# A change to a kernel

A Trainium2 kernel in Tile. Each change is traced through the code before it is run; then its result is given, and at the end why.

## The inputs

From the reference program:

~~~python
D_MODEL = 1024
BATCH = 1
SEQ = 512
DEPTH = 2
N_MIXERS = 2
N_A = (DEPTH + N_MIXERS - 1) // N_MIXERS
N_B = DEPTH // N_MIXERS
RWKV_HEAD = 64
RWKV_HEADS = D_MODEL // RWKV_HEAD
D_DECAY_LORA = max(32, int(round(1.8 * D_MODEL ** 0.5 / 32)) * 32)
D_AAA_LORA = max(32, int(round(1.8 * D_MODEL ** 0.5 / 32)) * 32)
D_MV_LORA = max(32, int(round(1.3 * D_MODEL ** 0.5 / 32)) * 32)
D_GATE_LORA = max(32, int(round(0.6 * D_MODEL ** 0.8 / 32)) * 32)
GN_EPS = RWKV_HEAD * 1e-5
ATT_HEADS = 16
ATT_HEAD_DIM = D_MODEL // ATT_HEADS
KV_LATENT = 128
IDX_HEADS = 8
IDX_DIM = 64
TOPK_MAX = 256
TOPK_DIV = 4
Q_BLOCK = 128
DSA_PROJ = ATT_HEADS * ATT_HEAD_DIM + KV_LATENT + IDX_HEADS * IDX_DIM + IDX_DIM + IDX_HEADS
REL_BUCKETS = 32
REL_MAX_DIST = 128
FFN_HIDDEN = -(-8 * D_MODEL // (3 * 256)) * 256
DEEPNORM_ALPHA = (2 * DEPTH) ** 0.25
DEEPNORM_BETA = (8 * DEPTH) ** -0.25
LN_EPS = 1e-5
DEPTH_2 = 1
D_CONV = D_MODEL // 2
CONV_WIDTH = 31
M_INNER = D_MODEL // 2
def setup_inputs(seed=0):
    out = dict(first_inputs(seed))
    for name, value in second_inputs(seed + 1).items():
        if name != "x":
            out[name + "_2"] = value
    return out
def setup_inputs(seed=0):
    import zlib
    import numpy as np
    out = dict(_drawn_inputs(seed))
    spreads = {}
    factors = {'rwkv_w1': 8.0,
     'rwkv_w2': 8.0,
     'rwkv_a1': 4.34,
     'rwkv_a2': 4.394,
     'rwkv_k_k': 8.0,
     'rwkv_k_a': 5.073,
     'rwkv_lnx_g': 8.0,
     'rwkv_lnx_b': 7.549,
     'dsa_kv_norm': 8.0,
     'b_ada_2': 3.035,
     'g_norm1_2': 8.0,
     'conv_dw_b_2': 8.0,
     'conv_ln_g_2': 8.0,
     'conv_ln_b_2': 8.0,
     'qk_conv_b_2': 8.0,
     'm_norm_g_2': 8.0,
     'g_norm2_2': 4.995,
     'b_rg_2': 8.0,
     'b_re_2': 7.502,
     'g_final_2': 2.756}
    for name, (base, spread) in spreads.items():
        noise = np.random.default_rng([zlib.crc32(name.encode()), seed]).standard_normal(out[name].shape)
        drawn = base * np.exp(spread * noise) if base else spread * noise
        out[name] = __import__('jax').numpy.asarray(drawn.astype(out[name].dtype))
    for name, factor in factors.items():
        out[name] = (out[name] * factor).astype(out[name].dtype)
    return out
~~~

## The kernel

This version passes the check below. Parts that the changes do not touch are left out, as marked.

~~~python
import math
import numpy as np
import concourse.bass as bass
import concourse.tile as tile
from contextlib import ExitStack
from concourse import mybir
F32 = mybir.dt.float32
F32R = mybir.dt.float32r
BF16 = mybir.dt.bfloat16
I32 = mybir.dt.int32
AF = mybir.ActivationFunctionType
OP = mybir.AluOpType
# ... lines 13 to 15 left out
T, D = 512, 1024
KT = D // 128
TT = T // 128
ALPHA = 4 ** 0.25
LN_EPS = 1e-5
RAW = 4
# ... lines 22 to 33 left out
    A = {k: np.asarray(v) for k, v in inp.items()}
# ... lines 35 to 119 left out
def build(tc, I, O, stop=None):
    nc = tc.nc
    V, S, G, PE, SP = nc.vector, nc.scalar, nc.gpsimd, nc.tensor, nc.sync
# ... lines 123 to 126 left out
    cst = st.enter_context(tc.tile_pool(name="cst", bufs=1))
# ... lines 128 to 131 left out
    def ps(tag="B", bufs=4):
        return psA.tile([128, 512], F32, tag=tag, bufs=bufs, name="ps" + tag)
    ident = cst.tile([128, 128], F32, name="ident")
# ... lines 135 to 146 left out
    def ada(i, blks):
        steps = [(b, k) for b in blks for k in range(KT)]
        with tc.tile_pool(name="ada", bufs=1, side="right") as P:
            ws = []
            adar = P.tile([128, 256], F32, name="adar2")
            V.memset(adar, 0.0)
            def load():
                ws.append(P.tile([128, D], F32, tag="adaw", bufs=16, name="adaw"))
# ... lines 155 to 162 left out
                    p = ps("A")
# ... lines 164 to 169 left out
                    p2 = ps("A")
# ... lines 171 to 176 left out
    def ada_steps(todo):
        steps = [(i, b, h, k) for i, b in todo for h in range(2) for k in range(KT)]
        ws = []
        def load():
            i, b, h, k = steps[len(ws)]
            ws.append((E.xp or adap).tile([128, 512], F32, tag="adaw", bufs=3, name="adaw"))
            SP.dma_start(ws[-1], I[f"ada_w{i}"][128 * k:128 * k + 128, D * b + 512 * h:D * b + 512 * h + 512])
        for _ in range(2):
# ... lines 185 to 188 left out
            p = ps("A")
# ... lines 190 to 200 left out
        last = None
        for n, (i, b, h, k) in enumerate(steps):
# ... lines 203 to 206 left out
                acc = (E.xp or adap).tile([128, 512], F32, tag="adac", bufs=2, name="adac")
# ... lines 208 to 215 left out
            if k == KT - 1:
                last = i, b, h, acc
            yield 1
        finish(*last)
    E = Ctx()
    E.xp = E.wx = None
    E.pool, E.raws = {}, []
    E.modd = modd
# ... lines 224 to 226 left out
        for _ in range(n):
# ... lines 228 to 232 left out
        E.M.late = late
# ... lines 234 to 254 left out
    def more_weights(n=7):
        P = tc.tile_pool(name="wx", bufs=1)
        p = P.__enter__()
        first = [1]
# ... lines 259 to 263 left out
        E.wx = parts
# ... lines 265 to 281 left out
    def first_products(srcs, le=V):
        ws = [wchunk(x, E.xp, le=le) for x in srcs]
        os = [ps("A") for _ in srcs]
        for t in range(2):
            ts = slice(256 * t, 256 * t + 256)
# ... lines 287 to 293 left out
    def ln_stats(i):
        mv = E.xp.tile([128, 4], F32, tag=f"mv{i}", bufs=1, name="mv")
        V.bn_aggr(mv[:, 0:2], E.s6[i])
        V.tensor_scalar(mv[:, 1:2], mv[:, 1:2], LN_EPS, None, OP.add)
        E.pool[0] = G.tensor_tensor(mv[:, 2:3], mv[:, 1:2], mhalf, OP.pow)
        V.tensor_scalar(mv[:, 3:4], mv[:, 0:1], mv[:, 2:3], -1.0, OP.mult, OP.mult)
        return mv
    mhalf = cst.tile([128, 1], F32, name="mhalf")
    V.memset(mhalf, -0.5)
    def open_main():
# ... lines 304 to 306 left out
        E.xp = st.enter_context(tc.tile_pool(name="main", bufs=1, side="right"))
        E.hp = st.enter_context(tc.tile_pool(name="resid", bufs=1, side="right"))
        E.res = new_res()
        E.hh_close = st.enter_context(ExitStack())
        hp = E.hh_close.enter_context(tc.tile_pool(name="feat", bufs=1, side="right"))
        E.hh = hp.tile([128, KT, T], F32R, name="hh")
        E.hl = hp.tile([128, KT, T], F32R, name="hl")
    def new_res():
        return [E.hp.tile([128, 1032], F32, tag=f"res{i}", bufs=1, name=f"res{i}")[:, 0:D] for i in range(TT)]
    def rows(idx, scale, q=S):
        E.arow = E.xp.tile([128, D], F32, tag="arow", bufs=1, name="arow")
        E.brow = E.xp.tile([128, D], F32, tag="brow", bufs=1, name="brow")
# ... lines 319 to 322 left out
    def out_proj(lhs, nk, wname, gt, finish, last=3, stats=True, begun=None, parts=None):
# ... lines 324 to 326 left out
        after = []
# ... lines 328 to 334 left out
        for n in range(2):
            ns = slice(512 * n, 512 * n + 512)
            acc = [ps("A") for _ in range(TT)]
            def prods(i, ch, w):
                ts = slice(128 * i, 128 * i + 128)
# ... lines 340 to 367 left out
    def to_feat(i, xn, Ac, Bc, parts=True):
        ts = slice(128 * i, 128 * i + 128)
        hs = []
        for q in range(2):
            h = E.xp.tile([128, 4, 128], F32, tag="adac", bufs=2, name="hf")
            ks = slice(4 * q, 4 * q + 4)
            o = ps("B")
# ... lines 375 to 390 left out
        return [E.xp.tile([128, 512], F32, tag="adaw", bufs=3, name="xn") for _ in range(2)]
# ... lines 392 to 401 left out
    def post_ln(i, Ac, Bc):
        mv = ln_stats(i)
# ... lines 404 to 412 left out
    def post_rms(i, Ac, Bc, keep=None):
        ss = E.xp.tile([128, 4], F32, tag=f"mv{i}", bufs=1, name="ss")
# ... lines 415 to 424 left out
    def ln_rms(i, Ac, Bc):
        mv = ln_stats(i)
# ... lines 427 to 435 left out
    def ffn(i, idx, ab, early):
        with tc.tile_pool(name="ffn", bufs=1) as P:
            ah = P.tile([128, 22, T], F32R, name="ah")
            al = P.tile([128, 22, T], F32R, name="al")
            hs = [(E.hh[:, k], E.hl[:, k]) for k in range(KT)]
# ... lines 441 to 445 left out
                    p = ps("B")
# ... lines 447 to 481 left out
def dsa(E):
    tc, nc, I, cst = E.tc, E.nc, E.I, E.cst
    V, S, G, PE, SP, ps, col, tap = E.V, E.S, E.G, E.PE, E.SP, E.ps, E.col, E.tap
    mm3, split, wchunk, ident, xp = E.mm3, E.split, E.wchunk, E.ident, E.xp
    MK = -3.0e38
    WIDE = 2
    hs = [(E.hh[:, k], E.hl[:, k]) for k in range(KT)]
    with tc.tile_pool(name="dsa", bufs=1) as P:
# ... lines 490 to 492 left out
            o = ps("B")
# ... lines 494 to 506 left out
        o = ps("B")
# ... lines 508 to 511 left out
        SP.dma_start(rbd, bass.AP(tensor=rb.tensor, offset=rb.offset + 127, ap=[rb.ap[0], [-1, 128], [1, 256]]))
# ... lines 513 to 519 left out
        o = ps("B")
# ... lines 521 to 535 left out
            o = ps("A")
# ... lines 537 to 546 left out
            o = ps("A")
# ... lines 548 to 560 left out
                o = ps("B")
# ... lines 562 to 579 left out
        def select(n):
            with tc.issue_after(E.lo.ins):
                for _ in range(n):
# ... lines 583 to 596 left out
        def tok(i):
            return slice(128 * i, 128 * i + 128)
        def latent_q(n):
            i, g = steps[n]
            o = ps("A")
# ... lines 602 to 606 left out
            if i < WIDE:
                ql = qls[n] = P.tile([128, 4, 128], F32, tag="ql", bufs=5, name="ql")
                S.activation(ql, ov, AF.Copy, scale=0.125)
                return
            qls[n] = [P.tile([128, 4, 128], F32, tag="ql", bufs=5, name="ql" + x).bitcast(F32R) for x in "hl"]
            S.activation(qls[n][0], ov, AF.Copy, scale=0.125)
            V.scalar_tensor_tensor(qls[n][1], ov, 0.125, qls[n][0].bitcast(F32), OP.mult, OP.subtract)
        def attend(n):
# ... lines 615 to 624 left out
            for u in range(4):
                o = ps("B")
# ... lines 627 to 637 left out
                S.activation(p[:, :k], p[:, :k], AF.Exp, bias=m[:, 2:3], accum_out=m[:, 3:4])
                V.reciprocal(m[:, 3:4], m[:, 3:4])
                if u in (3,):
                    S.activation(p[:, :k], p[:, :k], AF.Copy, scale=m[:, 3:4])
                else:
                    (G if u in () else V).tensor_scalar(p[:, :k], p[:, :k], m[:, 3:4], None, OP.mult)
                prs[n].append(p)
                yield 1
        def gathered(n):
# ... lines 647 to 649 left out
            ols.setdefault(i, []).append(ol)
            oO = ps("A")
            pT = None
            for s in range(i + 1):
                oT = ps("B")
                for u in range(4):
                    PE.transpose(oT[:, 128 * u:128 * u + 128], pr[u][:, 128 * s:128 * s + 128], ident)
# ... lines 657 to 662 left out
            S.activation(ol, oO.rearrange("p (a b) -> p a b", b=128), AF.Copy, scale=col("kvn"))
# ... lines 664 to 666 left out
                o = ps("A")
# ... lines 668 to 682 left out
        for _ in attend(0):
# ... lines 684 to 703 left out
    E.out_proj(lambda k: (E.hh[:, k], E.hl[:, k]), 8, "dsa_wo", gt, lambda t: E.post_ln(t, Ac, Bc), last=4)
# ... lines 705 to 707 left out
def mixer(E):
    tc, nc, I, cst = E.tc, E.nc, E.I, E.cst
    V, S, G, PE, SP, ps, col, tap = E.V, E.S, E.G, E.PE, E.SP, E.ps, E.col, E.tap
    mm3, split, wchunk, ident, xp = E.mm3, E.split, E.wchunk, E.ident, E.xp
    hs = [(E.hh[:, k], E.hl[:, k]) for k in range(KT)]
    xd = E.dram.tile([TT, 128, D], F32, name="xd")
    for i in range(TT):
        SP.dma_start(xd[i], E.res[i])
    with ExitStack() as s0:
# ... lines 717 to 721 left out
        def proj(m=128):
            wh, wl = weights()
            o = ps("B")
            mm3(o[:m], [((wh[:, 128 * k:128 * k + m], wl[:, 128 * k:128 * k + m]), hs[k]) for k in range(KT)])
# ... lines 726 to 731 left out
        r4 = [E.hp.tile([128, 1032], F32, tag=f"res{i}", bufs=1, name=f"vo{i}") for i in range(TT)]
# ... lines 733 to 754 left out
        def glu(j):
# ... lines 756 to 763 left out
            ups.append(up)
# ... lines 765 to 770 left out
        def taps(n):
            with tc.issue_after(E.lo.ins):
                for _ in range(n):
                    next(conv, 0)
        def values():
            for n in range(2):
                acc = [ps("A") for _ in range(TT)]
                for ch in range(4):
                    wh, wl = weights()
                    for u in range(2):
                        k = 2 * ch + u
                        us = slice(512 * u, 512 * u + 512)
                        for i in range(TT):
                            ts = slice(128 * i, 128 * i + 128)
                            PE.matmul(acc[i], hs[k][0][:, ts], wh[:, us], start=k == 0, stop=False)
                            PE.matmul(acc[i], hs[k][0][:, ts], wl[:, us], start=False, stop=False)
                            PE.matmul(acc[i], hs[k][1][:, ts], wh[:, us], start=False, stop=k == KT - 1)
# ... lines 788 to 801 left out
        def short(j):
# ... lines 803 to 807 left out
            S.activation(a, up[:, 0:T], AF.Copy, scale=qw[:, j, 0:1])
# ... lines 809 to 811 left out
            if j < 4:
                S.activation(qk[:, j], qk[:, j], AF.Copy, scale=128 ** -0.5)
        def gates(P):
# ... lines 815 to 840 left out
            for c in range(TT):
                ts = slice(128 * c, 128 * c + 128)
                V.tensor_tensor_scan(Gm[:, ts], ga[0:4, ts], ga[0:4, ts], mp[:, c:c + 1], OP.max, OP.max)
# ... lines 844 to 860 left out
            for c in range(TT):
                V.tensor_scalar(scd[:, c], ident[0:4, 0:4], sc4[:, c:c + 1], None, OP.mult)
            yield 1
            o = ps("B")
            PE.matmul(o[:, 0:16], ones[0:4], scd.rearrange("p c h -> p (c h)"), start=True, stop=True)
            S.copy(scb, o[:, 0:16])
            o = ps("B")
            for c in range(TT):
                PE.transpose(o[:, 128 * c:128 * c + 128], ga[:, 128 * c:128 * c + 128], ident)
# ... lines 870 to 874 left out
        with tc.tile_pool(name="mx1", bufs=1) as P1:
            gt = gates(P1)
            next(gt)
            for _ in values():
                taps(6)
            for j in short_order:
                short(j)
                taps(2)
                if j == 2:
                    for _ in gt:
                        pass
        P2 = s0.enter_context(tc.tile_pool(name="mx2", bufs=1))
        sel = P2.tile([4, 4, 128], F32, name="sel")
        V.tensor_copy(sel, ident[0:4, 0:4, None].to_broadcast([4, 4, 128]))
# ... lines 889 to 892 left out
        def tok(c):
            return slice(128 * c, 128 * c + 128)
        def scores(c):
            ts = tok(c)
            o = ps("B")
            PE.matmul(o, ident, upm, start=True, stop=False)
            for h in range(4):
                PE.matmul(o[:, 128 * h:128 * h + 128], sel[:, h], Gm[:, ts], start=False, stop=h == 3)
# ... lines 901 to 904 left out
            o = ps("B")
            for h in range(4):
                PE.matmul(o[:, 128 * h:128 * h + 128], qk[:, 4 + h, ts], qk[:, h, ts], start=True, stop=True)
            V.tensor_tensor(ex, v4(o), ex, OP.mult)
        def state(c):
            ts = tok(c)
            ex = exs[c]
            hx = hxs[c] = P2.tile([128, 4, 129], F32, tag="hx", bufs=2, name="hx")
            for p in range(2):
                oi = ps("A")
# ... lines 915 to 920 left out
                on = ps("A")
                for e in range(2):
                    PE.matmul(on[:, 129 * e:129 * e + 129], qk[:, 2 * p + e, ts], C[:, 2 * p + e], start=True, stop=True)
                for e in range(2):
                    h = 2 * p + e
                    S.activation(hx[:, h], on[:, 129 * e:129 * e + 129], AF.Copy, scale=gc[:, c, 32 + h:33 + h])
                V.tensor_tensor(hx[:, 2 * p:2 * p + 2], iv, hx[:, 2 * p:2 * p + 2], OP.add)
            if c < TT - 1:
                o = ps("B")
                for h in range(4):
                    PE.transpose(o[:, 128 * h:128 * h + 128], qk[:, 4 + h, ts], ident)
# ... lines 932 to 937 left out
                    on = ps("A")
# ... lines 939 to 952 left out
            mv = P2.tile([128, 4, 2], F32, tag="mv4", bufs=2, name="mv4")
            rsd = P2.tile([128, 4], F32, tag="rsd", bufs=2, name="rsd")
            for h in range(4):
                V.tensor_scalar(hx[:, h, 0:128], hx[:, h, 0:128], dn[:, h:h + 1], None, OP.mult)
                V.bn_stats(st6[:, h], hx[:, h, 0:128])
                V.bn_aggr(mv[:, h], st6[:, h])
            G.tensor_scalar(rsd, mv[:, :, 1], LN_EPS, 1.0, OP.add, OP.mult)
            G.tensor_tensor(rsd, rsd, E.mhalf.to_broadcast([128, 4]), OP.pow)
            hm = exs[c] = P2.tile([128, 4, 128], F32, tag="ex", bufs=2, name="hm")
            for h in range(4):
                V.tensor_scalar(hm[:, h], hx[:, h, 0:128], mv[:, h, 0:1], rsd[:, h:h + 1], OP.subtract, OP.mult)
            V.tensor_tensor(hm, hm, v4(og[c]), OP.mult)
        def turned(c):
            ts = tok(c)
            o = ps("B")
            for h in range(4):
                PE.transpose(o[:, 128 * h:128 * h + 128], exs[c][:, h], ident)
            S.copy(mh[:, :, ts], v4(o))
            V.tensor_tensor(ml[:, :, ts], v4(o), mh[:, :, ts].bitcast(F32), OP.subtract)
# ... lines 972 to 977 left out
        for c in range(1, TT):
            scores(c)
            gate_a(2 * c - 1)
            turned(c - 1)
# ... lines 982 to 984 left out
        turned(3)
        u4 = [E.hp.tile([128, 1032], F32, tag=f"res{i}", bufs=1, name=f"u{i}")[:, 0:1024].bitcast(F32R) for i in range(4)]
        us = [(u[:, 0:512], u[:, 512:1024]) for u in u4]
        def conv_norm():
            o = ps("B")
# ... lines 990 to 994 left out
            for j in range(4):
                sq.append(P.tile([128, T + 30], F32, tag="up", bufs=4, name="sq")[:, 0:T])
                S.activation(sq[j], yc[j], AF.Square)
            yield 1
            o = ps("B")
# ... lines 1000 to 1012 left out
                o = ps("B")
# ... lines 1014 to 1026 left out
        E.res = E.new_res()
        for i in range(TT):
            SP.dma_start(E.res[i], xd[i])
        ms = [(mh[:, k], ml[:, k]) for k in range(4)]
        for b in range(4):
            for j, o in fm4(b, ms):
                V.scalar_tensor_tensor(sgb[:, j], sgb[:, j], 1.0, o, OP.add, OP.mult)
                V.tensor_tensor(sgb[:, j], sgb[:, j], sga[:, j], OP.add)
                S.activation(E.hh[:, j], sgb[:, j], AF.Copy, scale=0.5)
# ... lines 1036 to 1040 left out
        E.moe_in(lambda keep: E.out_proj(lambda k: (E.hh[:, k], E.hl[:, k]), 8, "mx_wo", gt,
                                         lambda t: E.post_rms(t, Ac, Bc, keep), last=4, stats=False, parts=E.M.room))
SLOTS = 64
FIRST = 3
BIG = 4
SMALL = 14
ROOM = 7
def moe_prepare(E):
    tc, nc, I, cst = E.tc, E.nc, E.I, E.cst
    V, S, G, PE, SP, ps, col, tap = E.V, E.S, E.G, E.PE, E.SP, E.ps, E.col, E.tap
    xp, ident = E.xp, E.ident
    P = E.moe_pool = E.st.enter_context(tc.tile_pool(name="moe", bufs=1))
    M = E.M = Ctx()
    M.blocks = -(-T // SLOTS)
# ... lines 1055 to 1064 left out
    G.iota(it128, pattern=[[1, 128]], base=0, channel_multiplier=0, allow_small_or_imprecise_dtypes=True)
    M.it = it128
    it64 = P.tile([128, 2, 64], F32, name="it64")
    G.iota(it64, pattern=[[0, 2], [1, 64]], base=0, channel_multiplier=0, allow_small_or_imprecise_dtypes=True)
# ... lines 1069 to 1071 left out
    G.iota(idi, pattern=[[0, 2], [256, TT], [1, 2]], base=1, channel_multiplier=2)
# ... lines 1073 to 1086 left out
    M.ws = P.tile([128, TT, 2, 96], BF16, name="ws")
# ... lines 1088 to 1096 left out
    def places(b):
        eqs = []
        for i in range(TT):
# ... lines 1100 to 1103 left out
            eqs.append(eq)
# ... lines 1105 to 1118 left out
    def shares(eqs, sw):
        o = ps("B")
        table(eqs, M.ws, o[:, 0:96])
        S.copy(sw, o[:, 64:96])
        for q in (1, 0):
            V.tensor_tensor(sw, sw, o[:, 32 * q:32 * q + 32], OP.add)
    M.table, M.shares = table, shares
    M.places, M.entries = places, entries
    def room():
        t = P.tile([128, 2048], F32, tag="mraw", bufs=ROOM, name="mraw").bitcast(F32R)
        return t[:, 0:1024], t[:, 1024:2048]
    M.room = room
    def keep(i, xn, h):
        t = xp.tile([128, D], F32, tag="raw", bufs=RAW, name="htok")
        for q in range(2):
            f = slice(512 * q, 512 * q + 512)
# ... lines 1135 to 1137 left out
        o = ps("B")
# ... lines 1139 to 1142 left out
        o = ps("B")
        PE.transpose(o[:, 0:36], l0[0:36], ident[0:36, 0:36])
# ... lines 1145 to 1153 left out
    def first(hot, x, m, n):
# ... lines 1155 to 1159 left out
        V.tensor_tensor(hot, e, each(j, n), OP.is_equal)
    def route():
        V.tensor_reduce(m[:, 0], lg[:, :, 0:4], AX.X, OP.max)
        gh = w(4, "gh")
        first(gh, lg[:, :, 0:4], m[:, 0], 4)
# ... lines 1165 to 1168 left out
        first(M.oh[:, :, 0], le, m[:, 1], 32)
# ... lines 1170 to 1172 left out
        first(M.oh[:, :, 1], l2, m[:, 2], 32)
# ... lines 1174 to 1176 left out
        o = ps("B")
# ... lines 1178 to 1184 left out
        M.tab = ps("B")
        M.eqs = places(0)
        table(M.eqs, M.ids, M.tab[:, 0:64])
    def weights():
# ... lines 1189 to 1208 left out
        for q in range(3):
            V.tensor_copy(h, r)
            V.tensor_tensor(M.ws[:, :, :, 32 * q:32 * q + 32], M.oh, h[:, :, :, None].to_broadcast([128, TT, 2, 32]), OP.mult)
            if q < 2:
                V.tensor_tensor(r, r, h, OP.subtract)
        shares(M.eqs, M.sw)
    return keep
def moe(E):
    tc, nc, I, cst = E.tc, E.nc, E.I, E.cst
    V, S, G, PE, SP, ps, col, tap = E.V, E.S, E.G, E.PE, E.SP, E.ps, E.col, E.tap
    xp, ident, P, M = E.xp, E.ident, E.moe_pool, E.M
# ... lines 1220 to 1223 left out
    e32 = slice(0, 32)
    cnt = ps("B")
# ... lines 1226 to 1233 left out
    V.tensor_tensor(sc[:, 1], rows, ident[e32, e32], OP.mult)
# ... lines 1235 to 1241 left out
    G.iota(ec, pattern=[[0, 128]], base=0, channel_multiplier=1, allow_small_or_imprecise_dtypes=True)
    V.tensor_scalar(sc[:, 3], ident[e32, e32], sv[:, 1:2], None, OP.mult)
    o = ps("B")
# ... lines 1245 to 1254 left out
    def ranked(x, name, dt):
        o = ps("B")
        PE.transpose(o[0:32, 0:128], x, ident)
# ... lines 1258 to 1268 left out
    gf = xp.tile([128, D], F32, tag="arow", bufs=1, name="gf")
    S.dma_start(gf, I["rows"][26:27].to_broadcast([128, D]))
    def chunk(src):
        p, n = wbuf[chunk.n % len(wbuf)]
        chunk.n += 1
        t = p.tile([128, 2048], F32, tag="mraw", bufs=n, name="mraw")
# ... lines 1275 to 1277 left out
    def gather(tok, w):
        xg = xp.tile([128, D], F32, tag="raw", bufs=RAW, name="xg")
        with tc.issue_after(M.gathered[1].ins) if len(M.gathered) > 1 else ExitStack():
            G.memset(xg[0:w], 0.0)
        M.gathered.append(G.indirect_dma_start(out=xg[0:w], out_offset=None, in_=M.hd,
                                               in_offset=bass.IndirectOffsetOnAxis(ap=tok[0:w], axis=0), bounds_check=T - 1, oob_is_err=False))
        return xg, w
    def turned(xg, w):
        o = ps("B")
        for k in range(KT):
            PE.transpose(o[:, w * k:w * k + w], xg[0:w, 128 * k:128 * k + 128], ident[0:w, 0:w])
        x = xp.tile([128, D], F32R, tag="whi", bufs=3, name="xT").bitcast(F32)[:, 0:KT * w].rearrange("p (k t) -> p k t", t=w)
        S.copy(x, o[:, 0:KT * w].rearrange("p (k t) -> p k t", t=w))
        return x, w
    def tiles(w):
        n = 8 * w
        return [(j, slice(w * j, w * j + w), n * j, n) for j in range(128 // w)]
    def inner(wi, xs, jobs=()):
        os = [ps("A") for _ in xs]
        for c in range(4):
            wt = chunk(wi(c))
            for (x, w), o in zip(xs, os):
                for kk in range(2):
                    k = 2 * c + kk
                    for j, r, f, n in tiles(w):
                        PE.matmul(o[r, 0:n], x[:, k], wt[:, 1024 * kk + f:1024 * kk + f + n], start=k == 0, stop=k == KT - 1, tile_position=(0, w * j))
            if c < len(jobs):
                jobs[c]()
        a = xp.tile([128, 512], F32, tag="ptmp", bufs=2, name="ptmp")
        av = []
        for b, (o, (_, w)) in enumerate(zip(os, xs)):
            t = a[64 * b:64 * b + 64, 0:8 * w]
            S.activation(t, o[0:64, 0:8 * w], AF.Silu)
# ... lines 1311 to 1317 stand in the diff
            m = w // 16
            for u in range(m):
                PE.transpose(o[:, 64 * u:64 * u + 64], a[:, 128 * u:128 * u + 128], i)
            aTs.append(P.tile([128, 4, 64], F32, tag="aT", bufs=2, name="aT")[:, :, 0:w])
            S.copy(aTs[-1].rearrange("p (h u) t -> p u h t", u=m), o[:, 0:4 * w].rearrange("p (u h t) -> p u h t", u=m, t=w))
        oys = [ps("A") for _ in av]
        for c in range(2):
            wt = chunk(wd(c))
            for aT, oy, (_, w, _) in zip(aTs, oys, av):
                for u in range(2):
                    for n in range(2):
                        f = 1024 * u + 512 * n
# ... lines 1330 to 1335 stand in the diff
            V.scalar_tensor_tensor(y, oy, sw, gt, OP.mult, OP.mult)
            t = xp.tile([128, D], F32R, tag="wlo", bufs=3, name="ys")
            yh, yl = t[:, 0:512], t[:, 512:1024]
            S.copy(yh, y)
            V.tensor_tensor(yl, y, yh.bitcast(F32), OP.subtract)
            ys.append((yh, yl))
        return ys
    def overflow():
        o = P.tile([128, 32], F32, name="cnts")
        V.tensor_copy(o, cnt[:, 0:32])
        ex = P.tile([128, 32], F32, name="ex")
        t = P.tile([128, 32], F32, name="ex2")
        V.tensor_scalar(ex, o, 0.5, None, OP.is_gt)
        for b in range(1, T // 32):
            V.scalar_tensor_tensor(ex, o, 32 * b + 0.5, ex, OP.is_gt, OP.add)
# ... lines 1351 to 1355 left out
        G.iota(pc, pattern=[[0, 1]], base=0, channel_multiplier=1, allow_small_or_imprecise_dtypes=True)
# ... lines 1357 to 1375 left out
        for b in (1, 0, *range(2, M.blocks)):
            if b:
                eqs = M.places(b)
                o = ps("B")
                M.table(eqs, M.ids, o[:, 0:64])
                n = M.entries(o)
                sw = P.tile([128, 32], F32, tag="swb", bufs=2, name="swb")
                M.shares(eqs, sw)
            else:
                n, sw = sl, M.sw
            r = slice(2 * b, 2 * b + 2)
            S.dma_start(M.stab[r].rearrange("q p e -> (q p) e"), n[0:64])
            S.dma_start(M.swd[r].rearrange("q p e -> (q p) e"), sw[0:64])
            yield br
    def column(e, r):
        q = slice(r, r + 1) if isinstance(r, int) else bass.ds(r, 1)
        s2 = P.tile([128, 1], I32, tag="s2", bufs=2, name="s2")
        t2 = P.tile([128, 1], I32, tag="t2", bufs=BIG, name="t2")
        w2 = P.tile([128, 1], F32, tag="w2", bufs=BIG, name="w2")
        for j in range(4):
            for d, m in ((s2, M.stab), (w2, M.swd)):
                SP.dma_start(d[32 * j:32 * j + 32], m[q, :, bass.ds(e, 1)].rearrange("r p e -> p (r e)"))
        V.tensor_scalar(t2, s2, 1, None, OP.logical_shift_right)
        return t2, w2
    def matrices(e):
# ... lines 1401 to 1440 stand in the diff
    wbuf = [(P, ROOM)] * ROOM + [(P2, 4)] * 4
    over = overflow()
    xg = [gather(tk[:, 0:1], 64)], [gather(tk[:, 1:2], 64)]
    xs = [turned(*xg[0][0])]
    gt = P.tile([128, 512], F32, name="gt2")
    gb = xp.tile([128, D], F32, tag="raw", bufs=RAW, name="gb2")[:, 0:512]
    for h in range(2):
        f, r = slice(512 * h, 512 * h + 512), slice(64 * h, 64 * h + 64)
        S.dma_start(gt[r], E.modd[2][5:6, f].to_broadcast([64, 512]))
        S.dma_start(gb[r], I["rows"][25:26, f].to_broadcast([64, 512]))
    G.tensor_tensor(gt, gt, gb, OP.add)
    it = xp.tile([128, T], F32, tag="adaw", bufs=3, name="it")
    G.iota(it, pattern=[[1, T]], base=0, channel_multiplier=0, allow_small_or_imprecise_dtypes=True)
    M.sw = P.tile([128, 32], F32, name="sw0")
    swr = []
    big, middle, small = (list(x) for x in (range(FIRST, FIRST + BIG), range(FIRST + BIG, 32 - SMALL), range(32 - SMALL, 32)))
    ranks = list(range(FIRST)) + [small.pop() for _ in range(3)]
    while big or middle:
        for x in (big, middle, small, middle, small, middle):
            if x and (x is not small or len(x) > 2):
                ranks.append(x.pop())
    ranks += small
    def block(r):
        if r < FIRST:
            return [(lambda c, n=n: I["moe_" + n][r, c]) for n in ("gu", "down")], [(tk[:, r:r + 1], 64)], lambda: [M.sw[:, r:r + 1]]
        e = number(er[0:1, r:r + 1])
        ts, ws = [(tkr[:, r:r + 1], 32 if r >= 32 - SMALL else 64)], []
        if r < FIRST + BIG:
            t2, w2 = column(e, 2)
            ts.append((t2, 32))
            ws.append(w2)
        return matrices(e), ts, lambda: [swr[0][:, r:r + 1]] + ws
# ... lines 1473 to 1500 stand in the diff
                    if not hs:
# ... lines 1502 to 1515 stand in the diff
    nb = nc.values_load(br[0:1, 2:3], min_val=0, max_val=31)
    with tc.For_i(0, nb) as b:
        e = number(br[0:1, bass.ds(3 * b, 1)])
        t2, w2 = column(e, number(br[0:1, bass.ds(3 * b + 1, 1)], T // 32 - 1))
        wi, wd = matrices(e)
        y = outer(wd, inner(wi, [turned(*gather(t2, 32))]), [w2])[0]
        h = hot(t2)
        for i in range(TT):
            added(i, [(y, h)])
            final(i, P.tile([128, 2048], F32, tag="mraw", bufs=ROOM, name="yy"))
def rwkv(E):
    tc, nc, I, cst = E.tc, E.nc, E.I, E.cst
    V, S, G, PE, SP, ps, col, tap = E.V, E.S, E.G, E.PE, E.SP, E.ps, E.col, E.tap
    mm3, split, wchunk = E.mm3, E.split, E.wchunk
# ... lines 1530 to 1555 left out
    with tc.tile_pool(name="rw1", bufs=1) as P1:
# ... lines 1557 to 1565 left out
        def shifted(p, k):
            t = P1.tile([128, T], F32, tag="xs", bufs=5, name="xs")
            V.scalar_tensor_tensor(t, xx[:, k], col("mu", 8 * p + k), hx[:, k, 1:], OP.mult, OP.add)
            return t
        def shifted_parts(p):
            hl = []
            for k in range(KT):
# ... lines 1573 to 1576 left out
                hl.append((h, l))
            return hl
        with rwl:
            pw = ps("A")
            pg = ps("A")
            pg2 = ps("A")
            for k in range(KT):
                S.activation(hx[:, k, 1:], hx[:, k, 1:], AF.Identity, scale=A1[:, k:k + 1], bias=E.mcol[0][:, k:k + 1])
                (G if k % 2 else V).tensor_tensor(xx[:, k], hx[:, k, :T], hx[:, k, 1:], OP.subtract)
                xw, xa, xg = shifted(3, k), shifted(4, k), shifted(5, k)
# ... lines 1587 to 1589 left out
                PE.matmul(pg, l1[:, k, 128:256], xg, **f)
                PE.matmul(pg2[0:32], l1[:, k, 256:288], xg, **f)
# ... lines 1592 to 1605 left out
        G.tensor_copy(selT, E.ident[0:16, 0:16, None].to_broadcast([16, 16, 64]))
        rn = P1.tile([16, T], F32, name="rn")
        ss = ps("A")
        def squares(j, sq):
            for i in range(TT):
                PE.matmul(ss[:, 16 * i:16 * i + 16], sq[:, 128 * i:128 * i + 128], sel[:, j], start=j == 0 and i == 0,
                          stop=j == 7 and i == TT - 1)
        def normal(j):
            o = ps("B")
# ... lines 1615 to 1620 left out
        for p in (1, 0):
            hl = shifted_parts(p)
            for j in range(8):
                wh, wl = weights(I["w_rkv"][p, j], j % 2)
                o = ps("B")
                mm3(o, [((wh[:, 128 * k:128 * k + 128], wl[:, 128 * k:128 * k + 128]), hl[k]) for k in range(KT)])
                S.copy((R, K)[p][:, j], o)
                if p == 1:
                    sq = P1.tile([128, T], F32, tag="xs", bufs=5, name="sq")
                    S.activation(sq, o, AF.Square, scale=col("k_k", j))
# ... lines 1631 to 1633 left out
                elif j == 0:
                    squares(7, sqp)
                    rt = P1.tile([128, T], F32, tag="xs", bufs=5, name="rt")[:, 0:64]
                    S.activation(rt, ss[:, 0:64], AF.Sqrt)
                    V.tensor_scalar(rt, rt, 1e-12, None, OP.max)
                    V.reciprocal(rt, rt)
                    o = ps("B")
                    for i in range(TT):
                        PE.transpose(o[0:16, 128 * i:128 * i + 128], rt[:, 16 * i:16 * i + 16], E.ident)
# ... lines 1643 to 1649 left out
    P2 = s0b.enter_context(tc.tile_pool(name="rw2", bufs=1))
    B = P2.tile([128, 8, T], F32, name="B")
# ... lines 1652 to 1658 left out
    def tok(c):
        return slice(128 * c, 128 * c + 128)
# ... lines 1661 to 1663 left out
    def substitution(b):
        Dg = P4.tile([128, 32, 32], F32, tag="Dg", bufs=1, name="Dg")
        for q in range(16):
            bs = slice(32 * (q % 4), 32 * (q % 4) + 32)
# ... lines 1668 to 1683 left out
    def steps(b, n, after=None):
# ... lines 1685 to 1689 left out
    def values(n, w):
        q, a = n // 2, n % 2
        if a == 0:
            acc[:] = [ps("A"), ps("A")]
        for u in range(4):
            k = 4 * a + u
            us = slice(256 * u, 256 * u + 256)
            for i in range(TT):
                o, ts = acc[i // 2][:, 256 * (i % 2):256 * (i % 2) + 256], slice(128 * i, 128 * i + 128)
                f = k == 0 and i % 2 == 0
                PE.matmul(o, hl[k][0][:, ts], w[0][:, us], start=f, stop=False)
                PE.matmul(o, hl[k][0][:, ts], w[1][:, us], start=False, stop=False)
                PE.matmul(o, hl[k][1][:, ts], w[0][:, us], start=False, stop=k == KT - 1 and i % 2 == 1)
# ... lines 1703 to 1705 left out
    with tc.tile_pool(name="rw3", bufs=1) as P3:
# ... lines 1707 to 1710 left out
        def tt(tag, bufs=2):
# ... lines 1712 to 1714 left out
        def prep(j):
            js = slice(128 * j, 128 * j + 128)
            o = []
            for q in (slice(0, 64), slice(64, 128)):
                o.append(ps("B"))
                for i, (a, b) in enumerate(((wah, lr), (wah, lrl), (wal, lr))):
                    PE.matmul(o[-1], a[q, js], b[q], start=i == 0, stop=i == 2)
            sw, aj = (Vt[:, i, T * (j % 2):T * (j % 2) + T] for i in range(2))
            S.activation(sw, o[0], AF.Tanh, scale=0.5, bias=w0h[:, j:j + 1])
            S.activation(sw, sw, AF.Copy, scale=0.5, bias=0.5)
# ... lines 1725 to 1728 left out
            V.tensor_tensor_scan(C, rm, sw, 0.0, OP.mult, OP.add)
# ... lines 1730 to 1732 left out
            for u, f in enumerate((kap, -kap)):
                S.activation(cb[:, u], CC[:, j, :, 0], AF.Copy, scale=f)
# ... lines 1735 to 1745 left out
            o = ps("B")
# ... lines 1747 to 1757 left out
        def pairs(j):
            o = [ps("B"), ps("B")]
            for c in range(4):
                for e in range(2):
                    f = slice(64 * e, 64 * e + 64)
# ... lines 1763 to 1780 left out
        S.activation(PA, PA, AF.Exp, scale=-kap)
# ... lines 1782 to 1796 left out
    def merges(b):
        AT = PM.tile([128, 4, 8, 128], F32, tag="AT", bufs=1, name="AT")
        SP.dma_start(AT, atd[b])
        def prods(w, jobs):
            os = [ps("B") for _ in jobs]
            for h in range(8):
                for o, (out, inp, f) in zip(os, jobs):
                    PE.matmul(o[out, w * h:w * h + w], *f(h), start=True, stop=True, tile_position=(inp.start, out.start))
            return [o[out, 0:8 * w].rearrange("p (h x) -> p h x", x=w) for o, (out, _, _) in zip(os, jobs)]
# ... lines 1806 to 1809 left out
        def loads(c):
            for q in range(4):
                bs = slice(32 * q, 32 * q + 32)
                SP.dma_start(Tt[c][bs, :, bs], tsc[b][1][c, q].rearrange("h s t -> s h t"))
                if q < 3:
                    f = slice(32 * (q % 2), 32 * (q % 2) + 32)
                    SP.dma_start(Tn[bs, c, :, f], tsc[b][0][c, q].rearrange("h s t -> s h t"))
        now = [(slice(64 * g, 64 * g + 32), slice(64 * g + 32, 64 * g + 64)) for g in range(2)]
        l64, h64 = slice(0, 64), slice(64, 128)
        loads(0)
        before = None
        for c in range(5):
            jobs = []
            if c < 4:
# ... lines 1824 to 1827 left out
                for (lo, hi), o in zip(now, prods(32, [below(c, Y, *q) for q in now])):
# ... lines 1829 to 1831 left out
                for (lo, hi), p in zip(now, o):
# ... lines 1833 to 1835 left out
                jobs.append(below(c, Y64, l64, h64))
            if before:
                jobs.append(right(*before, l64, h64))
            o = prods(64, jobs)
            if c < 4:
                S.copy(Y64[h64], o[0])
            if before:
                last = V.tensor_copy(Tt[before[0]][l64, :, h64], o[-1])
            before = c, Y64
            E.fill(1)
            if c:
                yield last
    def inner(c, hf):
        tr = []
        for n, X in (("bT", B), ("kT", K)):
            if c == 3:
                continue
            o = ps("B")
            for p in range(4):
                PE.transpose(o[:, 128 * p:128 * p + 128], X[:, 4 * hf + p, tok(c)], E.ident)
            t = P5.tile([128, 4, 128], F32, tag=n, bufs=2, name=n)
            S.copy(t, v4(o))
            tr.append(t)
        gs = []
        for p in range(4):
            j = 4 * hf + p
            o = [ps("B"), ps("B")]
            for X, q, f in ((K, slice(0, 2), slice(0, 256)), (B, slice(1, 2), slice(256, 384))):
                for e in range(2):
                    r = slice(64 * e, 64 * e + 64)
                    PE.matmul(o[e][:, f], X[r, j, tok(c)], RA[r, j, q, tok(c)], start=True, stop=True)
            for e in range(2):
                t = P5.tile([128, 3, 128], F32, tag="gs", bufs=16, name="gs")
                V.tensor_tensor(t, o[e][:, 0:384].rearrange("p (a t) -> p a t", t=128), mk, OP.mult)
                gs.append(t)
        return tr, gs
    def chain(c, hf, pre, St):
        tr, gs = pre
        vt = Vt[:, c, 512 * hf:512 * hf + 512]
        o = ps("A")
        for p in range(4):
            if c:
                PE.matmul(o[:, 128 * p:128 * p + 128], KK[:, 4 * hf + p, tok(c)], St[:, p], start=True, stop=False)
            for e in range(2):
                f = slice(128 * p + 64 * e, 128 * p + 64 * e + 64)
# ... lines 1881 to 1883 left out
        o = ps("A")
# ... lines 1885 to 1889 left out
        if c < 3:
            bT, kT = tr
            o = ps("A")
            for p in range(4):
                f = slice(128 * p, 128 * p + 128)
# ... lines 1895 to 1905 left out
        o = ps("A")
        for p in range(4):
            if c:
                PE.matmul(o[:, 128 * p:128 * p + 128], R[:, 4 * hf + p, tok(c)], St[:, p], start=True, stop=False)
            for e in range(2):
                f = slice(128 * p + 64 * e, 128 * p + 64 * e + 64)
# ... lines 1912 to 1920 left out
        S.activation(sq, yc, AF.Square)
        V.tensor_reduce(m[:, :, 1], sq, AX.X, OP.add)
        V.tensor_scalar(m[:, :, 1], m[:, :, 1], 1.0 / 64, 64e-5, OP.mult, OP.add)
        G.tensor_tensor(m[:, :, 2], m[:, :, 1], E.mhalf.to_broadcast([128, 8]), OP.pow)
# ... lines 1925 to 1928 left out
        E.vv = G.tensor_tensor(vv, vv, bsc[:, c, 8 * hf:8 * hf + 8, None].to_broadcast([128, 8, 64]), OP.mult)
# ... lines 1930 to 1932 left out
    def gate_parts():
        g2, sg = [], []
        for i, n in enumerate((128, 32)):
            for src, res, w in ((I["lora2"][1 + i, 0:n], g2, D), (sgd[i, 0:n], sg, T)):
# ... lines 1937 to 1940 left out
                res.append((h, l))
# ... lines 1942 to 1945 left out
    def gated(c, n, g2, sg, gr, gb):
        ts, ns, js = tok(c), slice(512 * n, 512 * n + 512), slice(4 * n, 4 * n + 4)
        z, vt = R[:, js, ts], Vt[:, c, ns]
# ... lines 1949 to 1951 left out
        o = ps("B")
        mm3(o, [((sg[u][0][:, ts], sg[u][1][:, ts]), (g2[u][0][:, ns], g2[u][1][:, ns])) for u in range(2)])
        V.tensor_tensor(z, z, v4(o), OP.mult)
        o = ps("B")
        for u in range(4):
            PE.transpose(o[:, 128 * u:128 * u + 128], z[:, u], E.ident)
        return v4(o)
    gates = {4: [(0, 0), (0, 1)], 5: [(1, 0), (2, 0), (1, 1)], 6: [(3, 0), (2, 1)]}
    nxt = [inner(*order[0]), inner(*order[1])]
    first = merges(0)
    next(first)
    steps(1, 100)
    merged = list(first)[-1]
# ... lines 1965 to 1968 left out
    for n, (c, hf) in enumerate(order):
        St[hf] = chain(c, hf, nxt.pop(0), St[hf])
        steps(1, sp[n], aft)
        for _ in range(at[n]):
            more = more or merges(1)
            next(more)
        if n < 6:
            nxt.append(inner(*order[n + 2]))
# ... lines 1977 to 1983 left out
    last = gated(3, 1, *parts)
    s0b.close()
    E.open_main()
    for q, x, y in ((0, 0, 2), (1, 0, 2), (0, 2, 4), (1, 2, 3)):
        ks, ts = slice(4 * q, 4 * q + 4), slice(128 * x, 128 * y)
        split(E.hh[:, ks, ts], E.hl[:, ks, ts], KK[:, ks, ts])
    split(E.hh[:, 4:8, tok(3)], E.hl[:, 4:8, tok(3)], last)
    s0.close()
    def residual():
# ... lines 1993 to 1996 left out
        for i in range(TT):
            with tc.issue_after(E.raws[3 + i].ins):
                SP.dma_start(E.res[i], I["x"][:, i])
            G.tensor_scalar(E.res[i], E.res[i], ALPHA, 0.0, OP.mult, OP.add)
    Ac, Bc = E.ab_cols(0, 0, 3)
    close = E.more_weights()
    E.out_proj(lambda k: (E.hh[:, k], E.hl[:, k]), 8, "rwkv_wo", None, lambda t: E.post_ln(t, Ac, Bc), last=4, begun=residual)
# ... lines 2004 to 2006 left out
_OUTS = [((1, 512, 1024), "float32")]
def kernel(**inputs):
# ... lines 2009 to 2011 left out
    arrays, I = {}, {}
    for name, a in pack(inputs).items():
        arrays[f"in_{name}_dram"] = a
        I[name] = nc.dram_tensor(f"in_{name}_dram", a.shape, mybir.dt.from_np(a.dtype), kind="ExternalInput").ap()
    O = {"out": nc.dram_tensor("out_0_dram", _OUTS[0][0], F32, kind="ExternalOutput").ap()}
    with tile.TileContext(nc, schedule_with_timeline_sim=True) as tc:
        build(tc, I, O)
    r = _run(nc, [arrays], core_ids=[0])
    return r.results[0]["out_0_dram"]
~~~

## The check

Each version is built for the chip and then run in the instruction-level simulator with its race detector on. The run must end, and the outputs must be finite and agree with the reference within bounds. A version can fail by a data race, a semaphore race, a deadlock, NaN or inf, wrong values, a read of memory that it has not written, or a refusal by the build. The simulator fills memory that was never written with NaN and refuses most reads of bytes that still belong to an earlier tile. Tile gives a tile its slot at its first write; tiles of one tag take their slots in the order in which the code first writes them, while other ready work may be reordered; a deadlock over slots is found when the kernel is built. The race detector takes semaphore waits and drains, with what follows from them, as order. Queue order serves between TensorE's matmuls and transposes, except in the row-tile case below; on another engine it does not order a compute instruction's write after an earlier compute instruction's read, whatever the distance. It also counts as data races, when nothing orders them, two engines on one PSUM bank and 32-partition quadrant, reads included; two matmuls from different row tiles of one tiling mode into one bank and quadrant; and two Pool instructions in which different Q7 cores both read or both write the same 16 partitions, the cores being counted from each operand's start partition. A wait on an engine's compute instruction covers its earlier compute instructions. Most reads of SBUF or PSUM bytes last written under another tensor's name are refused, padding included.

## Change 1, to the kernel above

~~~diff
--- before.py
+++ after.py
@@ -1311,7 +1311,7 @@
             V.tensor_tensor(t, t, o[64:128, 0:8 * w], OP.mult)
             av.append((t, w, ident[64 * b:64 * b + 64, 64 * b:64 * b + 64]))
         return av
-    def outer(wd, av, sws):
+    def outer(wd, av, sws, jobs=()):
         aTs = []
         for a, w, i in av:
             o = ps("B")
@@ -1330,6 +1330,8 @@
                         j = 64 * n + (32 * u if w == 32 else 0)
                         PE.matmul(oy[j:j + w], aT[:, 2 * c + u], wt[:, f:f + 512], start=c == 0 and (u == 0 or w == 32),
                                   stop=c == 1 and (u == 1 or w == 32), tile_position=(0, j))
+            if c < len(jobs):
+                jobs[c]()
         ys = []
         for oy, sw in zip(oys, sws):
             y = P.tile([128, 512], F32, tag="y", bufs=2, name="y")
@@ -1401,40 +1403,50 @@
         return [(lambda c, n=n: I["moe_" + n][bass.ds(e, 1), c].rearrange("o p x -> (o p) x")) for n in ("gu", "down")]
     def number(src, top=31):
         return nc.values_load(src, engines=[mybir.EngineType.SP], min_val=0, max_val=top)
-    def hot(t):
+    def hot(t, h=None):
         tf = P.tile([128, 1], F32, tag="stf", bufs=2, name="stf")
         V.tensor_copy(tf, t)
-        h = xp.tile([128, T], F32, tag="adac", bufs=2, name="hot").bitcast(F32R)
+        if h is None:
+            h = xp.tile([128, T], F32, tag="adac", bufs=2, name="hot").bitcast(F32R)
         V.tensor_scalar(h, it, tf, None, OP.is_equal)
         return h
-    def added(i, ys):
-        o = [ps("B"), ps("B")]
+    def onto(i, o, ys, first=True, last=True):
         for b, (y, h) in enumerate(ys):
             for q in range(2):
                 for n in range(2):
                     r = slice(64 * n, 64 * n + 64)
-                    PE.matmul(o[n], h[r, 128 * i:128 * i + 128], y[q][r], start=b == 0 and q == 0, stop=b == len(ys) - 1 and q == 1)
+                    PE.matmul(o[n], h[r, 128 * i:128 * i + 128], y[q][r], start=first and b == 0 and q == 0,
+                              stop=last and b == len(ys) - 1 and q == 1)
+    def added(i, ys):
+        o = [ps("B"), ps("B")]
+        onto(i, o, ys)
         for n in range(2):
             f = slice(512 * n, 512 * n + 512)
             V.tensor_tensor(E.res[i][:, f], E.res[i][:, f], o[n], OP.add)
+    def base(i, bank):
+        o = []
+        for n in range(2):
+            o.append(ps(bank))
+            PE.matmul(o[n], ident, E.res[i][:, 512 * n:512 * n + 512], start=True, stop=False)
+        return o
+    def summed(i, o, t):
+        ss = xp.tile([128, 4], F32, tag=f"mv{i}", bufs=1, name="ss")
+        for n in range(2):
+            S.activation(t[:, D + 512 * n:D + 512 * n + 512], o[n], AF.Square, scale=D ** -0.5, accum_out=ss[:, n:n + 1])
+        G.tensor_scalar(ss[:, 2:3], ss[:, 0:1], ss[:, 1:2], 1e-6, OP.add, OP.add)
+        G.tensor_tensor(ss[:, 3:4], ss[:, 2:3], E.mhalf, OP.pow)
+        for n in range(2):
+            f = slice(512 * n, 512 * n + 512)
+            V.scalar_tensor_tensor(t[:, f], o[n], ss[:, 3:4], gf[:, f], OP.mult, OP.mult)
+            SP.dma_start(E.O["out"][0, 128 * i:128 * i + 128, f], t[:, f])
     def final(i, t):
         x = E.res[i]
         ss = xp.tile([128, 4], F32, tag=f"mv{i}", bufs=1, name="ss")
         S.activation(t[:, D:2 * D], x, AF.Square, accum_out=ss[:, 0:1])
         G.tensor_scalar(ss[:, 0:1], ss[:, 0:1], 1.0 / D, 1e-6, OP.mult, OP.add)
         G.tensor_tensor(ss[:, 1:2], ss[:, 0:1], E.mhalf, OP.pow)
-        if i == 0:
-            S.activation(t[:, D:2 * D], x, AF.Copy, scale=ss[:, 1:2])
-        for q in range(2):
-            f = slice(512 * q, 512 * q + 512)
-            if i == 0:
-                G.tensor_tensor(t[:, f], t[:, D + 512 * q:D + 512 * q + 512], gf[:, f], OP.mult)
-            else:
-                V.scalar_tensor_tensor(t[:, f], x[:, f], ss[:, 1:2], gf[:, f], OP.mult, OP.mult)
-            if i == TT - 1:
-                S.dma_start(E.O["out"][0, 128 * i:128 * i + 128, f], t[:, f])
-        if i < TT - 1:
-            S.dma_start(E.O["out"][0, 128 * i:128 * i + 128], t[:, 0:D])
+        V.scalar_tensor_tensor(t[:, 0:D], x, ss[:, 1:2], gf, OP.mult, OP.mult)
+        S.dma_start(E.O["out"][0, 128 * i:128 * i + 128], t[:, 0:D])
     E.hh_close.close()
     s2 = ExitStack()
     P2 = s2.enter_context(tc.tile_pool(name="moe2", bufs=1, side="right"))
@@ -1473,28 +1485,24 @@
     blocks = [block(r) for r in ranks[0:2]]
     prev = None
     ys, jobs = [], []
-    for e in range(33):
-        if e < 32:
-            a = inner(blocks[e][0][0], xs, jobs)
-            jobs = []
-            if e < 30:
-                blocks.append(block(ranks[e + 2]))
-            if e < 31:
-                xs = [turned(*x) for x in xg[(e + 1) % 2]]
-            if e < 30:
-                xg[e % 2][:] = [gather(*t) for t in blocks[e + 2][1]]
+    for e in range(32):
+        a = inner(blocks[e][0][0], xs, jobs)
+        jobs = []
+        if e < 30:
+            blocks.append(block(ranks[e + 2]))
+        if e < 31:
+            xs = [turned(*x) for x in xg[(e + 1) % 2]]
+        if e < 30:
+            xg[e % 2][:] = [gather(*t) for t in blocks[e + 2][1]]
         if e == 0:
             for f in filter(None, M.late):
                 with tc.issue_after(routed.ins):
                     f()
             swr.append(ranked(M.sw, "swr", F32))
-        if e == 32:
-            for job in jobs:
-                job()
-        if e > 0:
+        if 0 < e < 31:
             ws, ts, sw = blocks[e - 1]
             ys += zip(outer(ws[1], prev, sw()), ts)
-            if len(ys) > 1 or e >= 31:
+            if len(ys) > 1:
                 now, ys = ys[:2], ys[2:]
                 hs = []
                 def job(i, now=now, hs=hs):
@@ -1502,14 +1510,35 @@
                         hs.extend((y, hot(t)) for y, (t, _) in now)
                     added(i, hs)
                 jobs = [lambda i=i, f=job: f(i) for i in range(TT)]
-        prev = a
+        if e < 31:
+            prev = a
         if e > 1:
             br = next(over, None) or br
-    assert not ys
+    sums = {0: base(0, "B")}
+    ws, ts, sw = blocks[30]
+    ys += zip(outer(ws[1], prev, sw()), ts)
+    sums[1] = base(1, "A")
+    hs = [(y, hot(t)) for y, (t, _) in ys]
+    def before():
+        onto(0, sums[0], hs, False, False)
+        sums[2] = base(2, "B")
+        for i in (1, 2):
+            onto(i, sums[i], hs, False, False)
+    ws, ts, sw = blocks[31]
+    assert not jobs and len(ts) == 1 and len(hs) < 3
+    ht = xp.tile([128, T], F32, tag="adaw", bufs=3, name="hot").bitcast(F32R)
+    ys = outer(ws[1], a, sw(), [before])
+    ht = hot(ts[0][0], ht)
     for i in range(TT):
-        jobs[i]()
+        if i == TT - 1:
+            sums[i] = base(i, "A")
+            onto(i, sums[i], hs, False, False)
+        onto(i, sums[i], [(ys[0], ht)], False)
         p, n = wbuf[i]
-        final(i, p.tile([128, 2048], F32, tag="mraw", bufs=n, name="yy"))
+        summed(i, sums[i], p.tile([128, 2048], F32, tag="mraw", bufs=n, name="yy"))
+    for i in range(TT):
+        for n in range(2):
+            (S.copy if i < 3 else V.tensor_copy)(E.res[i][:, 512 * n:512 * n + 512], sums[i][n])
     s2.close()
     wbuf = [(P, ROOM)] * ROOM
     M.gathered = []
~~~

### Trace

1. Hunks in order.
   - `outer` gains `jobs`, called after the matmuls of weight chunk c.
   - `hot` takes an optional destination. `added` is split into `onto` plus the add.
   - New `base` makes two PSUM banks from E.res through `ident`. New `summed` normalises from PSUM, using tags mv{i} and mraw and DMAs from SP.
   - `final` is reduced to one Vector op and one DMA.
   - The loop runs to 32 instead of 33.
   - The new tail holds sums 0 and 2 in tag B and sums 1 and 3 in tag A, puts `ht` in tag adaw, and copies the sums back to E.res.

2. Does the loop leave the right pieces, so that the assert holds?
   - Middle is 7..17, 11 entries. Small has 14, and three are popped, leaving 11.
   - Each round takes 1 big, up to 3 middle and 2 small. Four rounds use 4 big, 11 middle (3+3+3+2) and 8 small, so 3 small remain at the end. The total is 6+4+11+8+3 = 32.
   - `blocks[29]`, `[30]` and `[31]` are therefore small, with one `ts` each.
   - Blocks 0..29 yield 30 + 4 = 34 outputs. Each trip adds at most 2 to at most 1 left over and removes 2, so 34 leaves 0 after e=30.
   - At e=31 `inner(..., xs, jobs)` runs four jobs at c=0..3 and `jobs = []` follows. `0 < e < 31` is false, so jobs stays empty. hs then has one entry and `len(ts) == 1`. The assert holds.

3. Is the right `a` consumed?
   - At e=30, `prev = a` comes after outer of block 29, so prev is block 30's. At e=31 prev is kept and `a` is block 31's.
   - The tail calls `outer(ws[1], prev, sw())` with `blocks[30]`, then `outer(ws[1], a, sw(), [before])` with `blocks[31]`. ptmp has 2 bufs and both are live, which fits.
   - Chunks are still taken in the order inner 31, outer 30, outer 31.

4. `over` is now advanced for e=2..31, 30 times. The printed loop yields 8 times (T/64 = 8 blocks). Lines 1357 to 1375 are left out, so any further yields there are unseen; 22 spare calls remain.

5. PSUM slots, tag A (4 banks). First writes run os31, oy30, s1a, s1b, oy31, s3a, s3b.
   - os31 is freed by Silu and the multiply in `inner`, so oy31 can enter beside oy30, s1a and s1b.
   - s3 needs two banks: those of oy30 and oy31. Each is read by `V.scalar_tensor_tensor(y, oy, sw, gt, ...)`, issued in its `outer` before `base(3, "A")`. Neither read depends on s3. No cycle.

6. Tag B: s0a, s0b, aT30, aT31, s2a, s2b.
   - s0 keeps two banks to the end. s2 needs the two that `S.copy(aTs[-1]...)` frees.
   - `before` runs after the first chunk's matmuls of outer 31, so aT31's copy already precedes it. No cycle.
   - At the end all 8 banks are sums, and nothing else asks for a bank until the copies have read them.

7. Does accumulation keep its bits?
   - `base` writes with `start=True, stop=False` over [128, 512], the full bank and all quadrants. `onto(..., False, ...)` never has start, so it adds.
   - The Trainium skill's PSUM page says a first_mm clears only its own bank's bits. Outer 31's starts fall in oy31, another bank.
   - The last call, `onto(i, sums[i], [(ys[0], ht)], False)`, has last=True, so the group closes before reading.
   - i=0, 1 and 2 get hs in `before`; i=3 gets hs in the loop. Each of the four gets block 30 once and block 31 once.

8. Row tiles: can two matmuls into one bank clash?
   - `onto` uses rows 64n..64n+63 into `o[n]`, so bank o[0] only sees row tile 0 and o[1] only row tile 64. `base` spans K=128 rows, a different tiling mode from K=64.
   - The check counts different row tiles of one tiling mode. Here each bank sees one 64-row tile plus the full array.
   - Banks reused from aT or oy are entered only after the S or V read has released them.

9. Operand legality.
   - `PE.matmul(o[n], ident, E.res[i][:, ...])`: ident is F32 and E.res is a F32 tile, N=512, one bank. The `onto` operands are F32R on both sides, as y comes from a F32R tile and h is bitcast. Each instruction is uniform in dtype.
   - Identity in F32 returns the residual without reduced input rounding by design.
   - `V.scalar_tensor_tensor(t[:, f], o[n], ss[:, 3:4], gf[:, f])` has one PSUM tensor input. The G operations touch only ss and mhalf in SBUF. Output writes go from SBUF by DMA.

10. Is `summed` right numerically?
    - Square with `scale=D ** -0.5` sums x²/D over 512 columns, into ss[:,0] and ss[:,1].
    - G forms ss0 + ss1 + 1e-6, then the power -0.5. That equals `final`'s 1/D, 1e-6 form. All four ss columns are written before they are read.
    - The two Pool instructions cover [128, 1] each, so each Q7 core reads only its own 16 partitions.

11. Bank sharing between S and V.
    - S reads o[0] and o[1], G waits for both accumulators, and V reads after G, so V's reads follow S's.
    - For i<3, `S.copy(E.res..., sums[i][n])` reads banks that V has read, with no data written in between. Is read after read on two engines ordered? Tile serialises any same-bank pair of two engines within a tensor, reads included, so a wait is placed. For i=3 the copy is on V, after V's own read.

12. E.res ordering.
    - base(i) reads after the jobs at e=31 added on V, a tracked read after write. The copy back writes E.res after reading a sum that depends on base's matmul, so PE's read is finished.
    - Thus `For_i`'s `added` and `final` find the unnormalised x including blocks 30 and 31, as they need.
    - `final` rewrites the output through the ACT queue after SP wrote it. Same DRAM bytes, a tracked dependence, so a wait on the DMA semaphore separates them.

13. SBUF slots.
    - `ht` takes adaw (3 bufs) beside the live `it`, size [128,512] as others. Its first write is in `hot(ts[0][0], ht)`, before the first `onto` that uses it.
    - hs takes one adac of 2, after the last jobs' pair is done with. wlo has 3 bufs: the jobs' pair, then block 30. Block 31 reuses one of the pair's, whose readers were issued at e=31.
    - yy takes mraw from `wbuf[i]`, i<4, all P with 7 slots, freed by weight matmuls already issued. `s2.close()` still follows the use of P2's chunks. No new tag and no larger tile in an old one, so no space growth.

14. Weighing. The arithmetic, slots and pieces all close. The riskiest access is the S copy of banks 0 to 2 beside V's read, closed by the bank serialisation in step 11; next is K=128 and K=64 matmuls in one bank, closed by step 8. What remains open is the unseen part of `overflow`. The forecast is a pass.

Verdict before the run: it passes the check (chance of passing: 82 in 100).

### Result

The version passed the check. It also gave the right result on a Trainium2 chip.

## Why change 1 passed

A near version was refused by the build:

~~~text
ValueError: I-20591: Engine Pool is invalid for TensorScalarPtr instruction. Must be DVE. A scalar_tensor_tensor runs only on the Vector engine (DVE), and the compiler refuses the program. Use nc.vector.scalar_tensor_tensor
  line 2047, in kernel: build(tc, I, O)
  line 476, in build: moe(E)
  line 1538, in moe: summed(i, sums[i], p.tile([128, 2048], F32, tag="mraw", bufs=n, name="yy"))
  line 1436, in summed: G.scalar_tensor_tensor(ss[:, 2:3], ss[:, 0:1], 1e-6, ss[:, 1:2], OP.add, OP.add)
~~~

From that version to this one:

~~~diff
--- before.py
+++ after.py
@@ -1434,5 +1434,5 @@
         for n in range(2):
             S.activation(t[:, D + 512 * n:D + 512 * n + 512], o[n], AF.Square, scale=D ** -0.5, accum_out=ss[:, n:n + 1])
-        G.scalar_tensor_tensor(ss[:, 2:3], ss[:, 0:1], 1e-6, ss[:, 1:2], OP.add, OP.add)
+        G.tensor_scalar(ss[:, 2:3], ss[:, 0:1], ss[:, 1:2], 1e-6, OP.add, OP.add)
         G.tensor_tensor(ss[:, 3:4], ss[:, 2:3], E.mhalf, OP.pow)
         for n in range(2):
~~~

The easiest place to break is the reciprocal root in `summed`, where two `accum_out` halves must be added to 1e-6 on the Pool engine before `G.tensor_tensor(ss[:, 3:4], ss[:, 2:3], E.mhalf, OP.pow)`.

The passing line is `G.tensor_scalar(ss[:, 2:3], ss[:, 0:1], ss[:, 1:2], 1e-6, OP.add, OP.add)`: one tensor input, a `[128, 1]` pointer scalar and an immediate. The near version had `G.scalar_tensor_tensor(ss[:, 2:3], ss[:, 0:1], 1e-6, ss[:, 1:2], OP.add, OP.add)`, with two tensor inputs. Both form the sum of the same three terms. The build refused the second: "Engine Pool is invalid for TensorScalarPtr instruction. Must be DVE", naming line 1436 in `summed`, called from the tail. The rule that decides it, that a scalar_tensor_tensor runs only on the Vector engine, comes from the message.

The other uses of that operation in `summed` are `V.scalar_tensor_tensor(t[:, f], o[n], ...)`, which is on the Vector engine and reads one PSUM tensor.

The rest of the tail holds too. `onto(i, sums[i], hs, False, False)` never clears the bank that `base` opened with `start=True`. Sums 0 and 2 take four banks of tag B, and sums 1 and 3 four of tag A. The identity matmul supplies the residual.

The trace in hindsight. The forecast was right. Steps 2 and 5 to 8, on pieces, banks, groups and row tiles, carried it, and their counts hold: 32 ranks, 34 outputs, 8 final banks.

Step 1 is false where it says `final` "is reduced to one Vector op and one DMA": it still holds an S activation and two G operations besides those.

Step 9 closed the Pool lines with "the G operations touch only ss and mhalf in SBUF". That tests memory only, never whether Pool may run the instruction, which is where the near version failed.

Step 9's claim on the F32 identity product was a guess; step 4 rested partly on left-out lines. The run settles the open doubt over `overflow` for these inputs.

To carry over. When small arithmetic is placed on the Pool engine, check that the engine may run that very instruction, not only that its operands lie in SBUF: here `scalar_tensor_tensor` was refused and `tensor_scalar` with a pointer scalar was built.
